# Gate projection and convolution-state row export of the even mixer, respread over the PE array's four 32-column groups

A Trainium2 kernel in raw Bass, reviewed for correctness before it was run.

## The reference

~~~python
import jax, jax.numpy as jnp
from jax import lax
import numpy as np
D_MODEL = 1024
BATCH = 1
SEQ = 256
DEPTH = 2
DEC_BATCH = 8
DEC_SEQ = 1
PAST_LEN = 2048
PAGE_SIZE = 128
N_EVEN = (DEPTH + 1) // 2
N_ODD = DEPTH // 2
MIX_A = D_MODEL // 2
MIX_B = D_MODEL - MIX_A
HG_HEAD_DIM = 128
HG_HEADS = MIX_A // HG_HEAD_DIM
GDN_HEAD_DIM = 128
GDN_HEADS = MIX_B // GDN_HEAD_DIM
GDN_CONV = 4
POOL_WINDOWS = (2, 4, 8, 16)
POOL_GROUPS = len(POOL_WINDOWS)
POOL_GROUP_DIM = D_MODEL // POOL_GROUPS
POOL_BUF = max(POOL_WINDOWS) - 1
D_FF = ((8 * D_MODEL // 3 + 127) // 128) * 128
IN_EVEN = 4 * MIX_A + 4 * MIX_B + 2 * GDN_HEADS
HG_CHUNK = 32
GDN_CHUNK = 64
EPS = 1e-6
kernel_name = 'hybrid_hgrn2_gdn_pool_decoder_step'
def rmsnorm(x, w):
    xf = x.astype(jnp.float32)
    y = xf * lax.rsqrt(jnp.mean(xf * xf, axis=-1, keepdims=True) + EPS)
    return (y * w.astype(jnp.float32)).astype(x.dtype)
def l2norm(t):
    return t * lax.rsqrt(jnp.sum(t * t, axis=-1, keepdims=True) + EPS)
def swiglu(h, wg, wu, wd):
    return (jax.nn.silu(h @ wg) * (h @ wu)) @ wd
def _chunks(t, c):
    b, T = t.shape[:2]
    n = -(-T // c)
    t = jnp.pad(t, [(0, 0), (0, n * c - T)] + [(0, 0)] * (t.ndim - 2))
    return jnp.moveaxis(t.reshape((b, n, c) + t.shape[2:]), 1, 0)
def _unchunks(o, T):
    n, b, c = o.shape[:3]
    return jnp.moveaxis(o, 0, 1).reshape((b, n * c) + o.shape[3:])[:, :T]
def hgrn2_recurrence(q, k, v, logg, s0):
    T = q.shape[1]
    c = min(HG_CHUNK, T)
    causal = jnp.tril(jnp.ones((c, c), dtype=bool))
    def step(s, inp):
        qc, kc, vc, gc = inp
        b = jnp.cumsum(gc, axis=1)
        diff = b[:, :, None] - b[:, None, :]
        dec = jnp.exp(jnp.where(causal[None, :, :, None, None], diff, -jnp.inf))
        att = jnp.einsum('bthk,btshk,bshk->bhts', qc, dec, kc)
        o = (jnp.einsum('bhts,bshv->bthv', att, vc)
             + jnp.einsum('bthk,bhkv->bthv', qc * jnp.exp(b), s))
        bl = b[:, -1]
        s = (jnp.exp(bl)[..., None] * s
             + jnp.einsum('bshk,bshv->bhkv', kc * jnp.exp(bl[:, None] - b), vc))
        return s, o
    xs = (_chunks(q, c), _chunks(k, c), _chunks(v, c), _chunks(logg, c))
    s, o = lax.scan(step, s0, xs)
    return _unchunks(o, T), s
def gated_delta_recurrence(q, k, v, g, beta, s0):
    T = q.shape[1]
    c = min(GDN_CHUNK, T)
    dv = v.shape[-1]
    incl = jnp.tril(jnp.ones((c, c), dtype=bool))
    strict = jnp.tril(jnp.ones((c, c), dtype=bool), -1)
    eye = jnp.eye(c, dtype=jnp.float32)
    def step(s, inp):
        qc, kc, vc, gc, bc = inp
        b = jnp.cumsum(gc, axis=1)
        bh = jnp.swapaxes(b, 1, 2)
        diff = bh[..., :, None] - bh[..., None, :]
        L = jnp.exp(jnp.where(incl, diff, -jnp.inf))
        kb = kc * bc[..., None]
        akk = jnp.where(strict, jnp.einsum('bthk,bshk->bhts', kb, kc) * L, 0.0)
        rhs = jnp.concatenate([vc * bc[..., None], kb * jnp.exp(b)[..., None]], axis=-1)
        rhs = jnp.swapaxes(rhs, 1, 2)
        sol = lax.linalg.triangular_solve(eye + akk, rhs, left_side=True, lower=True,
                                          unit_diagonal=True)
        u, w = sol[..., :dv], sol[..., dv:]
        v_new = u - jnp.einsum('bhck,bhkv->bhcv', w, s)
        aqk = jnp.einsum('bthk,bshk->bhts', qc, kc) * L
        o = (jnp.einsum('bthk,bhkv->bhtv', qc * jnp.exp(b)[..., None], s)
             + jnp.einsum('bhts,bhsv->bhtv', aqk, v_new))
        bl = bh[..., -1]
        s = (jnp.exp(bl)[..., None, None] * s
             + jnp.einsum('bhs,bshk,bhsv->bhkv', jnp.exp(bl[..., None] - bh), kc, v_new))
        return s, jnp.swapaxes(o, 1, 2)
    xs = (_chunks(q, c), _chunks(k, c), _chunks(v, c), _chunks(g, c), _chunks(beta, c))
    s, o = lax.scan(step, s0, xs)
    return _unchunks(o, T), s
def even_mixer(h, s_hg, s_gdn, conv_buf, lb, w_in, hg_norm_w, conv_w, a_log, dt_bias,
               gdn_norm_w, w_out):
    f32 = jnp.float32
    B, T, _ = h.shape
    p = h @ w_in
    sizes = (MIX_A, MIX_A, MIX_A, MIX_A, 3 * MIX_B, MIX_B, GDN_HEADS, GDN_HEADS)
    idx = np.cumsum(sizes)[:-1].tolist()
    qa, fa, ia, oga, qkv, z, a, bb = jnp.split(p, idx, axis=-1)
    def heads(t, n):
        return t.reshape(B, T, n, -1)
    lb = lb.astype(f32)
    fa32 = fa.astype(f32)
    logg = jnp.logaddexp(jnp.log(lb), jnp.log1p(-lb) + jax.nn.log_sigmoid(fa32))
    k_a = (1.0 - lb) * jax.nn.sigmoid(-fa32)
    q_a = jax.nn.silu(qa.astype(f32)) * HG_HEAD_DIM ** -0.5
    o_a, s_hg_new = hgrn2_recurrence(heads(q_a, HG_HEADS), heads(k_a, HG_HEADS),
                                     heads(ia.astype(f32), HG_HEADS), heads(logg, HG_HEADS),
                                     s_hg.astype(f32))
    o_a = rmsnorm(o_a, hg_norm_w) * jax.nn.sigmoid(heads(oga.astype(f32), HG_HEADS))
    ext = jnp.concatenate([conv_buf.astype(qkv.dtype), qkv], axis=1)
    conv = lax.conv_general_dilated(ext, conv_w.astype(ext.dtype)[:, None, :], (1,), 'VALID',
                                    dimension_numbers=('NWC', 'WIO', 'NWC'),
                                    feature_group_count=3 * MIX_B)
    conv = jax.nn.silu(conv.astype(f32))
    qb, kb, vb = jnp.split(conv, 3, axis=-1)
    qb = l2norm(heads(qb, GDN_HEADS)) * GDN_HEAD_DIM ** -0.5
    kb = l2norm(heads(kb, GDN_HEADS))
    g = -jnp.exp(a_log.astype(f32)) * jax.nn.softplus(a.astype(f32) + dt_bias.astype(f32))
    beta = jax.nn.sigmoid(bb.astype(f32))
    o_b, s_gdn_new = gated_delta_recurrence(qb, kb, heads(vb, GDN_HEADS), g, beta,
                                            s_gdn.astype(f32))
    o_b = rmsnorm(o_b, gdn_norm_w) * jax.nn.silu(heads(z.astype(f32), GDN_HEADS))
    o = jnp.concatenate([o_a.reshape(B, T, MIX_A), o_b.reshape(B, T, MIX_B)], axis=-1)
    y = o.astype(h.dtype) @ w_out
    return (y, s_hg_new.astype(s_hg.dtype), s_gdn_new.astype(s_gdn.dtype),
            ext[:, -(GDN_CONV - 1):].astype(conv_buf.dtype))
def pool_mixer(h, buf, pos0, w_in, w_grp, scale):
    f32 = jnp.float32
    B, T, _ = h.shape
    u = h @ w_in
    ext = jnp.concatenate([buf.astype(u.dtype), u], axis=1)
    cs = jnp.pad(jnp.cumsum(ext.astype(f32), axis=1), ((0, 0), (1, 0), (0, 0)))
    pos = pos0 + jnp.arange(T)
    o0 = POOL_BUF + 1
    diffs = []
    for gi, w in enumerate(POOL_WINDOWS):
        sl = slice(gi * POOL_GROUP_DIM, (gi + 1) * POOL_GROUP_DIM)
        win = cs[:, o0:o0 + T, sl] - cs[:, o0 - w:o0 - w + T, sl]
        cnt = jnp.minimum(pos + 1, w).astype(f32)[None, :, None]
        diffs.append(win / cnt - u[..., sl].astype(f32))
    d = jnp.stack(diffs, axis=2)
    y = jnp.einsum('btgc,gcd->btgd', d, w_grp.astype(f32)).reshape(B, T, D_MODEL)
    y = y * scale.astype(f32)
    return y.astype(h.dtype), ext[:, -POOL_BUF:].astype(buf.dtype)
def trunk(x, s_hg, s_gdn, s_conv, s_pool, pos0, prm):
    lb_all = jnp.cumsum(jax.nn.softmax(prm['hgrn_lb'].astype(jnp.float32), axis=0), axis=0)
    lb_all = lb_all - lb_all[:1]
    new_hg, new_gdn, new_conv, new_pool = [], [], [], []
    for li in range(DEPTH):
        x = x + 0.5 * swiglu(rmsnorm(x, prm['norm_ffn1'][li]), prm['ffn1_w_gate'][li],
                             prm['ffn1_w_up'][li], prm['ffn1_w_down'][li])
        h = rmsnorm(x, prm['norm_mix'][li])
        if li % 2 == 0:
            e = li // 2
            y, a, b, c = even_mixer(h, s_hg[e], s_gdn[e], s_conv[e], lb_all[e],
                                    prm['w_in_even'][e], prm['hgrn_norm_w'][e],
                                    prm['gdn_conv_w'][e], prm['gdn_a_log'][e],
                                    prm['gdn_dt_bias'][e], prm['gdn_norm_w'][e],
                                    prm['w_out_even'][e])
            new_hg.append(a)
            new_gdn.append(b)
            new_conv.append(c)
        else:
            o = li // 2
            y, pb = pool_mixer(h, s_pool[o], pos0, prm['pool_w_in'][o], prm['pool_w_group'][o],
                               prm['pool_scale'][o])
            new_pool.append(pb)
        x = x + y
        x = x + 0.5 * swiglu(rmsnorm(x, prm['norm_ffn2'][li]), prm['ffn2_w_gate'][li],
                             prm['ffn2_w_up'][li], prm['ffn2_w_down'][li])
    y = rmsnorm(x, prm['final_norm'])
    return y, jnp.stack(new_hg), jnp.stack(new_gdn), jnp.stack(new_conv), jnp.stack(new_pool)
def setup_inputs(seed: int = 0) -> dict:
    key = jax.random.key(seed)
    ks = jax.random.split(key, 32)
    f32 = jnp.float32
    def nrm(i, shape, s):
        return jax.random.normal(ks[i], shape, f32) * s
    dt = jnp.exp(jax.random.uniform(ks[10], (N_EVEN, GDN_HEADS), f32,
                                    np.log(1e-3).astype(np.float32), np.log(1e-1).astype(np.float32)))
    return {
        'x_prompt': nrm(0, (BATCH, SEQ, D_MODEL), 1.0),
        'x_sample': nrm(1, (DEC_BATCH, DEC_SEQ, D_MODEL), 1.0),
        'state_hgrn': nrm(2, (N_EVEN, DEC_BATCH, HG_HEADS, HG_HEAD_DIM, HG_HEAD_DIM), 0.5),
        'state_gdn': nrm(3, (N_EVEN, DEC_BATCH, GDN_HEADS, GDN_HEAD_DIM, GDN_HEAD_DIM), 0.1),
        'state_gdn_conv': nrm(4, (N_EVEN, DEC_BATCH, GDN_CONV - 1, 3 * MIX_B), 1.0),
        'state_pool': nrm(5, (N_ODD, DEC_BATCH, POOL_BUF, D_MODEL), 1.0),
        'hgrn_lb': 1.0 + nrm(6, (N_EVEN, MIX_A), 0.1),
        'w_in_even': nrm(7, (N_EVEN, D_MODEL, IN_EVEN), D_MODEL ** -0.5),
        'hgrn_norm_w': 1.0 + nrm(8, (N_EVEN, HG_HEAD_DIM), 0.05),
        'gdn_conv_w': nrm(9, (N_EVEN, GDN_CONV, 3 * MIX_B), 0.5),
        'gdn_a_log': jnp.log(jax.random.uniform(ks[11], (N_EVEN, GDN_HEADS), f32, 1.0, 16.0)),
        'gdn_dt_bias': dt + jnp.log(-jnp.expm1(-dt)),
        'gdn_norm_w': 1.0 + nrm(12, (N_EVEN, GDN_HEAD_DIM), 0.05),
        'w_out_even': nrm(13, (N_EVEN, D_MODEL, D_MODEL), D_MODEL ** -0.5),
        'pool_w_in': nrm(14, (N_ODD, D_MODEL, D_MODEL), D_MODEL ** -0.5),
        'pool_w_group': nrm(15, (N_ODD, POOL_GROUPS, POOL_GROUP_DIM, POOL_GROUP_DIM),
                            POOL_GROUP_DIM ** -0.5),
        'pool_scale': 1.0 + nrm(16, (N_ODD, D_MODEL), 0.1),
        'norm_ffn1': 1.0 + nrm(17, (DEPTH, D_MODEL), 0.05),
        'ffn1_w_gate': nrm(18, (DEPTH, D_MODEL, D_FF), D_MODEL ** -0.5),
        'ffn1_w_up': nrm(19, (DEPTH, D_MODEL, D_FF), D_MODEL ** -0.5),
        'ffn1_w_down': nrm(20, (DEPTH, D_FF, D_MODEL), D_FF ** -0.5),
        'norm_mix': 1.0 + nrm(21, (DEPTH, D_MODEL), 0.05),
        'norm_ffn2': 1.0 + nrm(22, (DEPTH, D_MODEL), 0.05),
        'ffn2_w_gate': nrm(23, (DEPTH, D_MODEL, D_FF), D_MODEL ** -0.5),
        'ffn2_w_up': nrm(24, (DEPTH, D_MODEL, D_FF), D_MODEL ** -0.5),
        'ffn2_w_down': nrm(25, (DEPTH, D_FF, D_MODEL), D_FF ** -0.5),
        'final_norm': 1.0 + nrm(26, (D_MODEL,), 0.05),
    }
def reference(x_prompt, x_sample, state_hgrn, state_gdn, state_gdn_conv, state_pool,
              hgrn_lb, w_in_even, hgrn_norm_w, gdn_conv_w, gdn_a_log, gdn_dt_bias, gdn_norm_w,
              w_out_even, pool_w_in, pool_w_group, pool_scale, norm_ffn1, ffn1_w_gate, ffn1_w_up,
              ffn1_w_down, norm_mix, norm_ffn2, ffn2_w_gate, ffn2_w_up, ffn2_w_down, final_norm):
    prm = dict(hgrn_lb=hgrn_lb, w_in_even=w_in_even, hgrn_norm_w=hgrn_norm_w,
               gdn_conv_w=gdn_conv_w, gdn_a_log=gdn_a_log, gdn_dt_bias=gdn_dt_bias,
               gdn_norm_w=gdn_norm_w, w_out_even=w_out_even, pool_w_in=pool_w_in,
               pool_w_group=pool_w_group, pool_scale=pool_scale, norm_ffn1=norm_ffn1,
               ffn1_w_gate=ffn1_w_gate, ffn1_w_up=ffn1_w_up, ffn1_w_down=ffn1_w_down,
               norm_mix=norm_mix, norm_ffn2=norm_ffn2, ffn2_w_gate=ffn2_w_gate,
               ffn2_w_up=ffn2_w_up, ffn2_w_down=ffn2_w_down, final_norm=final_norm)
    bp = x_prompt.shape[0]
    z_hg = jnp.zeros((N_EVEN, bp) + state_hgrn.shape[2:], state_hgrn.dtype)
    z_gdn = jnp.zeros((N_EVEN, bp) + state_gdn.shape[2:], state_gdn.dtype)
    z_conv = jnp.zeros((N_EVEN, bp) + state_gdn_conv.shape[2:], state_gdn_conv.dtype)
    z_pool = jnp.zeros((N_ODD, bp) + state_pool.shape[2:], state_pool.dtype)
    y_prompt, hg_p, gdn_p, conv_p, pool_p = trunk(x_prompt, z_hg, z_gdn, z_conv, z_pool, 0, prm)
    y_sample, hg_s, gdn_s, conv_s, pool_s = trunk(x_sample, state_hgrn, state_gdn, state_gdn_conv,
                                                  state_pool, PAST_LEN, prm)
    return (y_prompt, y_sample, hg_p, gdn_p, conv_p, pool_p, hg_s, gdn_s, conv_s, pool_s)
_drawn_inputs = setup_inputs
def setup_inputs(seed=0):
    import zlib
    import numpy as np
    out = dict(_drawn_inputs(seed))
    spreads = {}
    factors = {'hgrn_norm_w': 3.109, 'gdn_norm_w': 2.975, 'norm_ffn2': 3.9, 'pool_scale': 3.165}
    for name, (base, spread) in spreads.items():
        noise = np.random.default_rng([zlib.crc32(name.encode()), seed]).standard_normal(out[name].shape)
        drawn = base * np.exp(spread * noise) if base else spread * noise
        out[name] = __import__('jax').numpy.asarray(drawn.astype(out[name].dtype))
    for name, factor in factors.items():
        out[name] = (out[name] * factor).astype(out[name].dtype)
    return out
~~~

## The kernel before

This version passed the check below.

Parts that the change does not touch are left out, as marked.

~~~python
from contextlib import ExitStack
import numpy as np
import concourse.bass as bass
from concourse import mybir
F32 = mybir.dt.float32
F32R = mybir.dt.float32r
BF16 = mybir.dt.bfloat16
U16 = mybir.dt.uint16
ALU = mybir.AluOpType
ACT = mybir.ActivationFunctionType
P = 128
EPS = 1e-6
PROMPT, NSAMP = 256, 8
TOK = PROMPT + NSAMP
CH = PROMPT // P
D, DFF = 1024, 2816
KD, KF = D // P, DFF // P
BLK = 256
NB = DFF // BLK
HEADS, DH = 4, 128
MIX = D // 2
CONV = 4
CT = 3 * MIX // P
WINDOWS = (2, 4, 8, 16)
PBUF = max(WINDOWS) - 1
PAD = PBUF + 1
LEVELS = 7
SLOT = 1024
WARM, HOLD = 13, 8
RAW, SPL = 4, 4
LEAD = SPL - 1
READ = {1: 4, 2: 5, 4: 6, 5: 7}
GROUPS = (3, 2, 1, 0)
ORDER5 = (6, 7, 4, 5, 2, 3, 0, 1)
SUMB = (7, 5, 7, 7, 0, 2, 0)
POOLED = (5, 7, 8, 8, 7, 8, 7)
FFN_SLOTS = NB * 4 + KF
PROJ = [10, 11, 8, 9, 12, 13, 2, 3, 0, 1, 4, 5, 6, 7, 14, 15]
WO = [(0, 0), (1, 0), (0, 1), (1, 1), (2, 0), (2, 1), (3, 0), (3, 1)]
S_FFN = [0, FFN_SLOTS + 40, 2 * FFN_SLOTS + 40, 3 * FFN_SLOTS + 48]
S_PROJ = FFN_SLOTS
S_WOUT = S_PROJ + 32
S_PIN = 3 * FFN_SLOTS + 40
TOTAL = 4 * FFN_SLOTS + 48
assert S_PIN + 8 == S_FFN[3] and S_FFN[3] + FFN_SLOTS == TOTAL
C_NORM, C_SCALE, C_CONV, C_HGN, C_GDN, NPAR = 0, 56, 64, 112, 113, 114
def build(nc, A, O_):
    (x_prompt, x_sample, state_hgrn, state_gdn, state_conv, state_pool, w_in, hgn, conv_w, a_log,
     dt_bias, gdn_n, w_out, pool_in, pool_grp, pool_scale, n_ffn1, f1g, f1u, f1d, n_mix, n_ffn2, f2g, f2u,
     f2d, n_fin) = A
    (y_prompt, y_sample, hg_p, gdn_p, conv_p, pool_p, hg_s, gdn_s, conv_s, pool_s) = O_
    FFN_W = [(f1g[0], f1u[0], f1d[0]), (f2g[0], f2u[0], f2d[0]),
             (f1g[1], f1u[1], f1d[1]), (f2g[1], f2u[1], f2d[1])]
    FFN_NORM = [0, 2, 3, 5]
    ctx = ExitStack()
    with ctx:
        def sb(name, shape, dt=F32, on=None):
            return (on or ctx).enter_context(nc.sbuf_tensor(name, shape, dt))
        def sem(name):
            return ctx.enter_context(nc.semaphore(name))
        raw = sb("raw", [P, RAW, SLOT])
        w_hi = sb("w_hi", [P, SPL, SLOT], F32R)
        w_lo = sb("w_lo", [P, SPL, SLOT], F32R)
        x = sb("x", [P, KD, TOK])
        hn = sb("hn", [P, KD, TOK])
        rstd = sb("rstd", [P, TOK])
        ident = sb("ident", [P, P])
        mean_w = sb("mean_w", [P, P])
        ones = sb("ones", [P, P])
        upper = sb("upper", [P, P])
        strict = sb("strict", [P, P])
        lvl = sb("lvl", [P, 2 * LEVELS + 1, P], BF16)
        par = sb("par", [P, NPAR])
        eps = sb("eps", [P, 1])
        WAB = sb("WAB", [P, KD, 8])
        SEL = sb("SEL", [P, 4, NSAMP])
        ab8 = sb("ab8", [8, 8])
        with ExitStack() as ffn_space:
            x_hi = sb("x_hi", [P, KD, TOK], F32R, ffn_space)
            x_lo = sb("x_lo", [P, KD, TOK], F32R, ffn_space)
            a_hi = sb("a_hi", [P, KF, TOK], F32R, ffn_space)
            a_lo = sb("a_lo", [P, KF, TOK], F32R, ffn_space)
            sg = sb("sg", [P, 2, TOK], on=ffn_space)
            pr = sb("pr", [P, 2, TOK], on=ffn_space)
        XH = sb("XH", [P, KD * TOK])
        XL = sb("XL", [P, KD * TOK])
        HS1, HS2, TOTS = XL[:, 0:512], XL[:, 512:1024], XL[:, 1024:2048]
        PT = sb("PT", [P, 32, TOK])
        C = sb("C", [P, CT, TOK])
        O = sb("O", [P, KD, TOK])
        DEC = sb("DEC", [P, 8, P])
        AT = sb("AT", [P, 8, P])
        with ExitStack() as xw_space:
            xw_hi = sb("xw_hi", [P, KD, TOK], F32R, xw_space)
            xw_lo = sb("xw_lo", [P, KD, TOK], F32R, xw_space)
        TU = sb("TU", [P, 16, P])
        T = TU[:, 0:8, :]
        U = TU[:, 8:16, :]
        CROW = TU[:, :, :].rearrange("p i n -> p (i n)")[:, 0:CT * P]
        XVK = sb("XVK", [P, 24, P])
        X = XVK[:, 0:8, :]
        VT = XVK[:, 8:16, :]
        KT = XVK[:, 16:24, :]
        VN = sb("VN", [P, 8, P])
        KTf = KT.rearrange("p i n -> p (i n)")
        QK4 = KTf[:, 128:256].rearrange("p (h bh bl m) -> p h bh bl m", h=4, bh=2, bl=4)
        READS = KTf[:, 256:768]
        HQ4 = KTf[:, 768:896].rearrange("p (y z bh bl m) -> p y z bh bl m", y=2, z=2, bh=2, bl=4)
        HREADS = (KTf[:, 896:1024], KTf[:, 0:128])
        QE = sb("QE", [P, 4, P])
        S1 = sb("S1", [P, 4, P])
        S2 = sb("S2", [P, 4, P])
        PTf = PT[:, :, :].rearrange("p a b -> p (a b)")
        QP, KS = PTf[:, 16 * TOK:16 * TOK + 1024], PTf[:, 16 * TOK + 1024:16 * TOK + 2048]
        ATT = PTf[:, 16 * TOK + 2048:16 * TOK + 3072].rearrange("p (i n) -> p i n", n=P)
        HVT = PTf[:, 0:1024].rearrange("p (i n) -> p i n", n=P)
        HKT = PTf[:, 1024:2048].rearrange("p (i n) -> p i n", n=P)
        GG = sb("GG", [P, 4, TOK])
        SBUFS = sb("SBUFS", [P, 2, NSAMP, P])
# ... lines 120 to 122 left out
                    .rearrange("p (b n) -> p b n", n=P)
            if j in (4, 5):
                return XH[:, (j - 4) * 1024:(j - 3) * 1024].rearrange("p (b n) -> p b n", n=P)
            return SBUFS[:, j % 2]
        RN = sb("RN", [P, TOK])
        part_sel = sb("part_sel", [P, 48])
        qscale = sb("qscale", [P, 1])
        RN2 = sb("RN2", [P, TOK])
        KVH = sb("KVH", [P, 2, 32], F32R)
        KV3 = sb("KV3", [P, 2, 3, 32])
        KM = sb("KM", [96, HEADS, P], F32R)
        VM = sb("VM", [96, NSAMP, P], F32R)
        fold = sb("fold", [96, 32])
        headm = sb("headm", [96, HEADS])
        diagm = sb("diagm", [96, NSAMP])
        WV = sb("WV", [P, 5, 32])
        CB = sb("CB", [P, CT, 24])
        SMALL = sb("SMALL", [P, 384])
        cnt = sb("cnt", [P, 4, 16])
        rinv = sb("rinv", [P, 3])
        GB = XVK[0:8, :, :].rearrange("p i n -> p (i n)")[:, 0:8 * TOK].rearrange("p (a t) -> p a t", a=8)
        ROWS2 = O[:, :, :].rearrange("p a b -> p (a b)")
        PBUFR = SBUFS[:, :, :, :].rearrange("p a b n -> p (a b n)")
        ps = ctx.enter_context(nc.psum_tensor("ps", [P, 8, 512], F32))
        psA = ps[:, 4:6, :].rearrange("p b (i n) -> p (b i) n", n=P)
# ... lines 148 to 170 left out
        block = ctx.enter_context(nc.Block())
        rstd2 = rstd[:, :].unsqueeze(1).broadcast_to([P, 2, TOK])
        def group_w(half):
            return (DEC, AT)[half][:, :, :].rearrange("p a b -> p (a b)").rearrange("p (a n) -> p a n", n=256)
# ... lines 175 to 241 left out
        def even_scalar(act, tick, link, norm, root):
            A = nc.scalar
# ... lines 244 to 255 left out
            act.wait_ge(st("conv_hist_T"), 1)
            A.copy(CB[:, :, :], ps[:, 6, 0:CT * 24].rearrange("p (c r) -> p c r", c=CT)).then_inc(st("conv_hist"), 1)
            tap0(4)
            slots(6, 7)
            act.wait_ge(st("gate_rows"), 1)
            A.activation(GB[:, 6, :], GB[:, 7, :], ACT.Sigmoid).then_inc(st("gate_act"), 1)
            link(A.activation(GB[:, 1, :], GB[:, 0, :], ACT.Abs))
            link(A.activation(GB[:, 3, :], GB[:, 1, :], ACT.Exp, scale=-1.0))
            slots(7, 8)
            A.activation(ab8[:, 2:3], ab8[:, 1:2], ACT.Exp)
            A.activation(GB[:, 4, :], GB[:, 3, :], ACT.Ln, bias=1.0).then_inc(st("gate_act"), 1)
            slots(8, 10)
            tap0(0)
# ... lines 269 to 333 left out
            gates = [lambda: A.activation(PT[:, 12:16, :], PT[:, 12:16, :], ACT.Sigmoid),
                     lambda: A.activation(PT[:, 28:32, :], PT[:, 28:32, :], ACT.Silu).then_inc(st("gates"), 1)]
            def read_rows(y):
                act.wait_ge(st("samp_read"), y + 2)
# ... lines 338 to 372 left out
            samples_stored(act, (2, 3))
            A.copy(O[:, 0:4, 0:PROMPT], psC.rearrange("p (h c) t -> p h (c t)", h=4)).then_inc(st("o_copied"), 1)
            act.wait_ge(st("o_copied"), 1)
            act.wait_ge(st("so"), 2)
# ... lines 377 to 386 left out
            act.wait_ge(st("norm_ss"), 3)
            A.activation(RN2[:, :], ps[:, 6, 0:TOK], ACT.Sqrt, bias=eps[:, 0:1], scale=1.0 / DH).then_inc(st("norm_root"), 1)
            samples_stored(act, (4, 5))
            for k in range(KD):
# ... lines 391 to 410 left out
        def _(act):
# ... lines 412 to 427 left out
            def scaled(n, d):
                out = parts(n)[0][:, d, :] if n < 6 else XH[:, d * TOK:(d + 1) * TOK]
                nc.scalar.activation(out, x[:, d, :], ACT.Identity,
                                     scale=par[:, 8 * n + d:8 * n + d + 1]).then_inc(xwhi_done, 1)
            def norm(n, tiles=range(KD)):
                for z in tiles:
# ... lines 434 to 436 left out
            def root(n):
                act.wait_ge(ss_done, n + 1)
                nc.scalar.activation(rstd[:, :], ps[:, sum_bank(n), 0:TOK], ACT.Sqrt, bias=eps[:, 0:1]).then_inc(root_done, 1)
            def ffn(n):
                s0, b0 = S_FFN[n], NB * n
# ... lines 442 to 485 left out
            act.wait_ge(st("par_T"), 1)
            nc.scalar.copy(par[:, 0:C_CONV], ps[:, 0, TOK:TOK + C_CONV]).then_inc(st("par_ok"), 1)
            act.wait_ge(st("par_ok"), 1)
            act.wait_ge(const_done, 2)
# ... lines 490 to 504 left out
            act.wait_ge(st("par_T"), 2)
            nc.scalar.copy(par[:, C_CONV:NPAR], ps[:, 4, C_CONV:NPAR]).then_inc(st("par_ok"), 1)
            ffn(0)
            even_scalar(act, tick, link, norm, root)
# ... lines 509 to 522 left out
        def even_vector(dve, tick, link, residual, weighted, root_inverse):
            V = nc.vector
# ... lines 525 to 529 left out
            def tap(c0, j):
                back = CONV - 1 - j
                for c in range(c0, c0 + 4):
                    w = C_CONV + j * CT + c
                    ins = V.scalar_tensor_tensor(C[:, c, back:PROMPT], PT[:, 16 + c, 0:PROMPT - back],
                                                 par[:, w:w + 1], C[:, c, back:PROMPT], ALU.mult, ALU.add)
                return ins
            def evac(n):
                dve.wait_ge(used, S_PROJ + 2 * n + 2)
                b, z = PROJ[n], 2 * ((n + 1) % 2)
                V.tensor_tensor(PT[:, 2 * b:2 * b + 2, :], ps[:, z:z + 2, 0:TOK], rstd2, ALU.mult)\
                    .then_inc(p_ready, 1)
            slots(0, 2)
            root_inverse(1)
            evac(0)
            dve.wait_ge(st("ab_in"), 48)
            V.tensor_tensor(WAB[:, :, :], WAB[:, :, :], par[:, 8:16].unsqueeze(2).broadcast_to([P, KD, 8]), ALU.mult)\
                .then_inc(st("wab"), 1)
            slots(2, 4)
            evac(1)
            slots(4, 6)
            dve.wait_ge(st("tap0"), 1)
            link(tap(4, 2))
            dve.wait_ge(st("gb_mm"), 1)
            dve.wait_ge(st("consts"), 2)
            link(V.tensor_tensor(GB[:, 7, :], ps[0:8, 7, 0:TOK], rstd[0:8, :], ALU.mult))
            V.tensor_scalar(GB[:, 0, :], GB[:, 7, :], ab8[:, 0:1], None, ALU.add).then_inc(st("gate_rows"), 1)
            dve.wait_ge(st("gate_rows"), 1)
            link(V.tensor_scalar(GB[:, 2, :], GB[:, 0, :], 0.0, None, ALU.max))
            slots(6, 7)
            link(tap(4, 1))
            slots(7, 8)
            tap(4, 0)
            dve.wait_ge(st("gate_act"), 2)
            link(V.tensor_tensor(GB[:, 2, :], GB[:, 2, :], GB[:, 4, :], ALU.add))
            V.tensor_scalar(GB[:, 5, :], GB[:, 2, :], ab8[:, 2:3], -1.0, ALU.mult, ALU.mult).then_inc(st("gate_rows"), 1)
            slots(8, 9)
            dve.wait_ge(st("tap0"), 2)
            link(tap(0, 2))
            slots(9, 10)
            link(tap(0, 1))
            slots(10, 11)
# ... lines 572 to 575 left out
            def wall(j):
                return par[:, C_CONV + j * CT:C_CONV + (j + 1) * CT].unsqueeze(2).broadcast_to([P, CT, NSAMP])
            cs = C[:, :, PROMPT:TOK]
            hist = CB[:, :, :].rearrange("p c (b r) -> p c b r", r=CONV - 1)
            tmp = SMALL[:, 256:256 + CT * NSAMP].rearrange("p (c b) -> p c b", c=CT)
            link(V.tensor_tensor(cs, PT[:, 16:28, PROMPT:TOK], wall(CONV - 1), ALU.mult))
            for j in range(CONV - 1):
                link(V.tensor_tensor(tmp, hist[:, :, :, j], wall(j), ALU.mult))
                ins = V.tensor_tensor(cs, cs, tmp, ALU.add)
                if j < CONV - 2:
                    link(ins)
            ins.then_inc(st("conv"), 1)
            dve.wait_ge(st("conv"), 1)
            dve.wait_ge(st("gate_rows"), 2)
            dve.wait_ge(st("gate_act"), 1)
            for y in range(2):
                ins = V.tensor_tensor(SMALL[0:8, 256 + 32 * y:288 + 32 * y].rearrange("p (h b) -> p h b", h=4),
                                      GB[:, 5 + y, PROMPT:TOK].unsqueeze(1).broadcast_to([8, 4, NSAMP]),
                                      ident[0:8, 4 * y:4 * y + 4].unsqueeze(2).broadcast_to([8, 4, NSAMP]), ALU.mult)
            ins.then_inc(st("gate_rows"), 1)
            slots(13, 14)
            dve.wait_ge(st("crow_T"), 1)
            V.tensor_copy(CROW[0:11, :].rearrange("p (b n) -> p b n", n=512), ps[0:11, 4:7, :]).then_inc(st("crow"), 1)
            slots(14, 15)
            dve.wait_ge(st("tap0"), 3)
            link(tap(8, 2))
            slots(15, 16)
            link(tap(8, 1))
            tap(8, 0).then_inc(st("conv"), 1)
            dve.wait_ge(st("gb_tok"), 1)
            tokv = SMALL[:, 0:32].rearrange("p (c y j) -> p c y j", c=2, y=2)
            beta = SMALL[:, 56:64]
            V.tensor_copy(beta.rearrange("p (c h) -> p c h", c=2), tokv[:, :, 1, 4:8])
            link(V.tensor_scalar(SMALL[:, 72:80].rearrange("p (c h) -> p c h", c=2), tokv[:, :, 1, 4:8], -1.0,
                                 None, ALU.mult))
# ... lines 611 to 614 left out
            for i in range(8):
                ins = V.tensor_scalar(DEC[:, i, :], psA[:, i, :], SMALL[:, 40 + i:41 + i], 0.0, ALU.add, ALU.min)
            ins.then_inc(st("dec_diff"), 1)
            slots(16, 18)
# ... lines 619 to 623 left out
            link(V.tensor_copy(SMALL[:, 80:88], DEC[:, :, P - 1]))
            link(V.tensor_tensor(AT[:, :, :], DEC[:, :, :], strict[:, :].unsqueeze(1).broadcast_to([P, 8, P]),
                                 ALU.mult))
            link(V.tensor_tensor(DEC[:, :, :], DEC[:, :, :], upper[:, :].unsqueeze(1).broadcast_to([P, 8, P]),
                                 ALU.mult))
            for y, t0 in ((0, 4), (1, 0)):
# ... lines 630 to 645 left out
            V.tensor_tensor(QE[:, :, :], QE[:, :, :], C[:, 0:4, P:2 * P], ALU.mult).then_inc(st("gdn_in"), 1)
            smp = slice(PROMPT, TOK)
            def hb(ap):
                return ap.rearrange("p (h b) -> p h b", h=4)
# ... lines 650 to 652 left out
            for bh in range(2):
                for y in range(2):
                    ins = V.tensor_copy(QK4[:, :, bh, :, 2 * bh + y],
                                        C[:, 4 * y:4 * y + 4, PROMPT + 4 * bh:PROMPT + 4 * bh + 4])
            ins.then_inc(st("qk4"), 1)
            rd = ps[:, 6, :].rearrange("p (h bl m) -> p h bl m", h=4, bl=4)[:, :, :, 0:4]\
# ... lines 659 to 662 left out
            def kv_parts(y, keys, values):
# ... lines 664 to 667 left out
                k3, v3 = KV3[:, 0], KV3[:, 1]
                V.tensor_copy(k3[:, 0:2, :], hi[:, 0, :].unsqueeze(1).broadcast_to([P, 2, 32]))
                V.tensor_copy(v3[:, 0:3:2, :], hi[:, 1, :].unsqueeze(1).broadcast_to([P, 2, 32]))
                V.tensor_tensor(hb(k3[:, 2, :]), keys, hb(hi[:, 0, :]), ALU.subtract)
                V.tensor_tensor(hb(v3[:, 1, :]), values, hb(hi[:, 1, :]), ALU.subtract).then_inc(st("kv3"), 1)
            def kv_rows(y):
                dve.wait_ge(st("kv_T"), y + 1)
                if y:
                    dve.wait_ge(st("samp_outer"), 4)
                V.tensor_tensor(KM[:, :, :], ps[0:96, 7, 256:384].unsqueeze(1).broadcast_to([96, HEADS, P]),
                                headm[:, :].unsqueeze(2).broadcast_to([96, HEADS, P]), ALU.mult)
                V.tensor_tensor(VM[:, :, :], ps[0:96, 7, 384:512].unsqueeze(1).broadcast_to([96, NSAMP, P]),
                                diagm[:, :].unsqueeze(2).broadcast_to([96, NSAMP, P]), ALU.mult)\
                    .then_inc(st("kv_rows"), 1)
            idb = ident[:, :].unsqueeze(1).broadcast_to([P, 8, P])
            def mask(m):
                return lvl[:, m, :].bitcast(U16).unsqueeze(1).broadcast_to([P, 8, P])
            dve.wait_ge(st("conv_rows_out"), 32)
            V.tensor_copy(T[:, :, :], idb)
            slots(26, 27)
            link(V.tensor_copy(U[:, :, :], idb))
            slots(27, 28)
            dve.wait_ge(st("gdn_in"), 1)
            V.copy_predicated(U[:, :, :], mask(0), AT[:, :, :])
            slots(28, 29)
            dve.wait_ge(st("tiles_T"), 2)
            V.copy_predicated(T[:, :, :], mask(LEVELS), psA).then_inc(st("inv_tc"), 1)
            dve.wait_ge(st("tok_T"), 1)
            dve.wait_ge(st("gb_rows_mm"), 1)
            V.memset(X[:, :, :], 0.0).then_inc(st("inv"), 1)
# ... lines 698 to 721 left out
            slots(31, 32)
            g = GG[:, :, 0:PROMPT]
            tots = []
            def level_update(l):
# ... lines 726 to 755 left out
            def new_state(j):
                dve.wait_ge(st("samp_dec"), j + 1)
                dve.wait_ge(st("samp_outer"), j + 1)
                V.tensor_tensor(SV(j), SV(j), psD, ALU.add).then_inc(st("samp_new"), 1)
            kv_rows(0)
            for r in range(LEVELS + 1):
# ... lines 762 to 798 left out
            link(V.tensor_tensor(hb(WV[:, 4, :]), hb(ps[:, 7, 160:192]), PT[:, 8:12, smp], ALU.mult))
            V.tensor_tensor(O[:, 4:8, smp], hb(rdq), hb(WV[:, 2, :]), ALU.add).then_inc(st("so"), 1)
            V.tensor_tensor(O[:, 0:4, smp], hb(SMALL[:, 256:288]), hb(WV[:, 4, :]), ALU.add).then_inc(st("so"), 1)
            totc = tots[-1].rearrange("p (h c) -> p h c", h=4)[:, :, 1:2].broadcast_to([P, 4, P])
            hs1v, hs2v = [a.rearrange("p (h n) -> p h n", h=4) for a in (HS1, HS2)]
# ... lines 804 to 806 left out
            dve.wait_ge(st("hs_mm"), 2)
            V.tensor_tensor(HS2, HS2, ps[:, 3, :], ALU.add).then_inc(st("hs2"), 1)
            dve.wait_ge(st("s1_mm"), 2)
            dve.wait_ge(st("ebt"), 1)
# ... lines 811 to 837 left out
            dve.wait_ge(st("s2_mm"), 1)
            V.tensor_tensor(S2[:, :, :], S2[:, :, :], psB[:, 4:8, :], ALU.add).then_inc(st("s2"), 1)
            gated(1)
            def out_ended(d):
# ... lines 842 to 852 left out
        def odd_vector(dve, tick, link, residual, root_inverse):
            V = nc.vector
            W = PAD + TOK
# ... lines 856 to 899 left out
        def _(dve):
# ... lines 901 to 930 left out
            def root_inverse(n):
                dve.wait_ge(root_done, n + 1)
                nc.vector.reciprocal(rstd[:, :], rstd[:, :]).then_inc(rstd_done, 1)
                dve.wait_ge(rstd_done, n + 1)
            def ffn(n):
# ... lines 936 to 943 left out
                def factor(b, i=None):
                    dve.wait_ge(silu_done, v(b + 1, i, 2))
                    nc.vector.tensor_tensor(sg[:, :, :], sg[:, :, :], rstd2, ALU.mult).then_inc(sg_done, 1)
                def prod(b, i=None):
                    dve.wait_ge(sg_done, v(b + 1, i, 2))
                    dve.wait_ge(used, v(s0 + 4 * (b - b0) + 4, i, 8))
                    st4 = 4 * ((b - b0 + (n == 3)) % 2) + 2
                    nc.vector.tensor_tensor(pr[:, :, :], sg[:, :, :], ps[:, st4:st4 + 2, 0:TOK], ALU.mult)\
                        .then_inc(prod_done, 1)
                def lo_a(b, i=None):
                    dve.wait_ge(ahi_done, v(b + 1, i, 2))
                    f = 2 * (b - b0) if i is None else i * 4 + 2 * (b - b0)
                    nc.vector.tensor_tensor(a_lo[:, bass.ds(f, 2), :], pr[:, :, :],
                                            a_hi[:, bass.ds(f, 2), :].bitcast(F32), ALU.subtract)\
                        .then_inc(alo_done, 1)
# ... lines 959 to 985 left out
                dve.wait_ge(alo_done, b0 + NB)
                with dve.Fori(0, 2 if n < 3 else 1) as i:
                    for f in range(5, 13):
                        tick(s1 + f, i)
                for f in range(13, KF - 1 if n == 3 else 13):
                    tick(s1 + f)
                residual(0.5, lambda d: (res_done, 7 * n + d + 1) if d < KD - 1 else (used, s1 + KF), FFN_NORM[n] + 1)
                tick(s1 + KF - 1)
            nc.vector.memset(mean_w[:, :], 1.0 / D).then_inc(const_done, 1)
            nc.vector.memset(eps[:, :], EPS)
            nc.vector.memset(ones[:, :], 1.0).then_inc(const_done, 1)
            dve.wait_ge(st("consts"), 1)
            link(nc.vector.tensor_tensor(fold[:, :], ident[0:96, 0:32], ident[0:96, 32:64], ALU.add))
            link(nc.vector.tensor_tensor(fold[:, :], fold[:, :], ident[0:96, 64:96], ALU.add))
            f3 = fold[:, :].rearrange("p (h b) -> p h b", h=4)
            nc.vector.tensor_tensor(headm[:, :], f3[:, :, 0], f3[:, :, 1], ALU.add)
            link(nc.vector.tensor_tensor(diagm[:, :], f3[:, 0, :], f3[:, 1, :], ALU.add))
            for b in range(2, NSAMP):
                if b < 4:
                    nc.vector.tensor_tensor(diagm[:, :], diagm[:, :], f3[:, b, :], ALU.add)
                ins = nc.vector.tensor_tensor(headm[:, :], headm[:, :], f3[:, :, b], ALU.add)
                if b < NSAMP - 1:
                    link(ins)
            for gi, w in enumerate(WINDOWS):
                link(nc.vector.memset(cnt[:, gi, :], 1.0 / w))
                for t in range(w - 1):
                    ins = nc.vector.memset(cnt[:, gi, t:t + 1], 1.0 / (t + 1))
                link(ins)
            for z in range(0, KD, 2):
                dve.wait_ge(x_T, z + 1)
                nc.vector.tensor_copy(x[:, z, :], ps[:, z, 0:TOK]).then_inc(x_done, 2)
            dve.wait_ge(x_done, 8)
            dve.wait_ge(st("par_ok"), 1)
            weighted(0, 0)
            for y in range(2):
                dve.wait_ge(*((hi_done, 1) if y else (st("hi_half"), 1)))
                nc.vector.tensor_tensor(w_lo[:, 0, y * 512:(y + 1) * 512], raw[:, 0, y * 512:(y + 1) * 512],
                                        w_hi[:, 0, y * 512:(y + 1) * 512].bitcast(F32), ALU.subtract)\
                    .then_inc(lo_done if y else st("lo_half"), 1)
# ... lines 1025 to 1038 left out
            dve.wait_ge(st("root_T"), 1)
            nc.vector.reciprocal(rinv[:, 0:2], ps[:, 1, 0:2])
            nc.vector.reciprocal(rinv[0:NSAMP, 2:3], ps[0:NSAMP, 1, 2:3]).then_inc(rstd_done, 1)
            dve.wait_ge(rstd_done, 7)
            dve.wait_ge(st("y_T"), 2)
            nc.vector.tensor_scalar(PTf[:, D:2 * D].rearrange("p (a b) -> p a b", a=2), ps[:, 4:6, :], rinv[:, 1:2],
                                    None, ALU.mult).then_inc(st("y_ok1"), 1)
        def even_tensor(pe, mm, three, blk_slot, first_slots, xw_slot):
            tr = nc.tensor.transpose
            first_slots(S_PROJ, 2, 1)
            for q in range(2):
# ... lines 1050 to 1054 left out
                        pe.wait_ge(p_ready, n - 1)
                    blk_slot(S_PROJ + q, q % 2, 2 * ((n + 1) % 2))
            ch = [(c, h) for c in range(2) for h in range(4)]
            hc = [(h, c) for h in range(4) for c in range(2)]
            slots(4, 6)
            pe.wait_ge(st("consts"), 2)
            pe.wait_ge(st("hist_in"), 16)
            for c in range(CT):
                ins = tr(ps[:, 6, c * 24:(c + 1) * 24], ROWS2[0:24, c * P:(c + 1) * P], ident[0:24, 0:24])
            ins.then_inc(st("conv_hist_T"), 1)
            pe.wait_ge(st("wab"), 1)
            for k in range(KD):
                ins = mm(ps[0:8, 7, 0:TOK], WAB[:, k, :], x[:, k, :], start=k == 0, stop=k == KD - 1)
            ins.then_inc(st("gb_mm"), 1)
            slots(6, 14)
            pe.wait_ge(p_ready, 6)
            pe.wait_ge(st("conv_hist"), 1)
            for c in range(CT):
                ins = tr(ps[0:11, 4 + c // 4, c % 4 * P:(c % 4 + 1) * P], PT[:, 16 + c, PROMPT - 3:TOK], ident[:, :])
            ins.then_inc(st("crow_T"), 1)
            slots(14, 16)
            pe.wait_ge(st("gate_act"), 1)
            pe.wait_ge(st("gate_rows"), 2)
            pe.wait_ge(st("crow"), 1)
            for c in range(2):
                for y, row in ((0, 5), (1, 6)):
                    ins = tr(ps[:, 6, 16 * c + 8 * y:16 * c + 8 * y + 8], GB[:, row, c * P:(c + 1) * P], ident[0:8, 0:8])
            ins.then_inc(st("tok_T"), 1)
            pe.wait_ge(st("gate_rows"), 3)
            mm(ps[:, 7, 0:64], ones[0:8, :], SMALL[0:8, 256:320], start=True, stop=True).then_inc(st("gb_rows_mm"), 1)
            slots(16, 17)
# ... lines 1086 to 1089 left out
            for i, (c, h) in enumerate(ch):
                ins = mm(psA[:, i, :], gt[:, c, 0, h:h + 1].broadcast_to([P, P]), upper[:, :], start=True, stop=True)
            ins.then_inc(st("cum_mm"), 1)
            pe.wait_ge(st("norm_sq"), 1)
# ... lines 1094 to 1105 left out
            for y, t0 in ((0, 4), (1, 0)):
                if y:
                    pe.wait_ge(st("qk_n"), 1)
                for h in range(4):
                    rows, one = slice(32 * h, 32 * h + 32), 32 * h + 4 * t0
                    ins = mm(ps[:, 4 + h, 0:TOK], ident[rows, one:one + 1].broadcast_to([32, P]), RN[rows, :],
                             start=True, stop=True)
                ins.then_inc(st("norm_bc"), 1)
# ... lines 1114 to 1171 left out
            for r in range(LEVELS + 1):
# ... lines 1173 to 1189 left out
                if r in (4, 7):
                    y = r // 7
                    pe.wait_ge(st("read_rows"), y + 2)
                    tr(ps[:, 6, 256 + y * P:256 + (y + 1) * P], HREADS[y], ident[:, :]).then_inc(st("read_T"), 1)
                if inverse:
                    pe.wait_ge(st("inv_xc"), r)
# ... lines 1196 to 1310 left out
        def odd_tensor(pe, mm, three, first_slots, xw_slot):
            tr = nc.tensor.transpose
            W = PAD + TOK
# ... lines 1314 to 1345 left out
        def _(pe):
# ... lines 1347 to 1380 left out
            def opening(banks):
# ... lines 1382 to 1391 left out
                pe.wait_ge(st("conv_par_in"), 16 * 3)
                nc.tensor.transpose(ps[:, 4, 0:NPAR], prow[0:NPAR, :], ident[0:NPAR, 0:NPAR]).then_inc(st("par_T"), 1)
                xw_slot(2, 0, banks + 2)
                norm(0)
# ... lines 1396 to 1462 left out
            pe.wait_ge(x_done, 2)
            nc.tensor.transpose(ps[:, 0, TOK:TOK + C_CONV], prow[0:C_CONV, :], ident[0:C_CONV, 0:C_CONV])\
                .then_inc(st("par_T"), 1)
            pe.wait_ge(const_done, 2)
# ... lines 1467 to 1475 left out
            def back(c, half):
                n = P if c < CH else NSAMP
                for d in range(4 * half, 4 * half + 4):
                    ins = nc.tensor.transpose(ps[0:n, 2 + 2 * c + half, d % 4 * P:(d % 4 + 1) * P],
                                              XH[:, d * TOK + c * P:d * TOK + c * P + n], ident[:, :])
                return ins
            pe.wait_ge(xwhi_done, 8 * 6 + 4)
# ... lines 1483 to 1491 left out
            for c in range(3):
                n = P if c < CH else NSAMP
                ins = mm(ps[0:n, 1, c:c + 1], rstd[0:1, c * P:c * P + n], ones[0:1, 0:1], start=True, stop=True)
            ins.then_inc(st("root_T"), 1)
            for c in range(1, 3):
                back(c, 1).then_inc(st("y_T"), 1)
        @block.gpsimd
        def _(pool):
            G = nc.gpsimd
            n_chain = [0]
            def link(ins):
                n_chain[0] += 1
                ins.then_inc(pool_chain, 1)
                pool.wait_ge(pool_chain, n_chain[0])
            link(G.memset(ident[:, :], 0.0))
            G.affine_select(out=ident[:, :], in_=ident[:, :], compare_op=ALU.not_equal, fill=1.0, base=0,
                            pattern=[[-1, P]], channel_multiplier=1).then_inc(st("consts"), 1)
            pool.dma_start(prow[C_CONV:C_HGN, :], conv_w[0].rearrange("j (c p) -> (j c) p", p=P))\
                .then_inc(st("conv_par_in"), 16)
            pool.dma_start(prow[C_HGN:C_HGN + 1, :], hgn).then_inc(st("conv_par_in"), 16)
            pool.dma_start(prow[C_GDN:C_GDN + 1, :], gdn_n).then_inc(st("conv_par_in"), 16)
            link(G.memset(ab8[:, :], 0.0))
            pool.dma_start(ab8[0:4, 0:1], dt_bias.rearrange("a h -> h a")).then_inc(st("ab_in"), 16)
            pool.dma_start(ab8[0:4, 1:2], a_log.rearrange("a h -> h a")).then_inc(st("ab_in"), 16)
            pool.dma_start(WAB[:, :, :], w_in[0, :, 4096:4104].rearrange("(k p) n -> p k n", p=P))\
                .then_inc(st("ab_in"), 16)
            def sum_squares(n):
                acc = hn[:, tile_of(n, 0), :]
                pool.wait_ge(sq_done, 8 * n + 1)
                for z in range(1, POOLED[n]):
                    pool.wait_ge(sq_done, 8 * n + z + 1)
                    ins = G.tensor_tensor(acc, acc, hn[:, tile_of(n, z), :], ALU.add)
                    if z < POOLED[n] - 1:
                        link(ins)
                ins.then_inc(pooled, 1)
            sum_squares(0)
            G.memset(upper[:, :], 1.0)
# ... lines 1529 to 1533 left out
            G.memset(lvl[:, 0:2 * LEVELS, :], 0.0)
            link(G.tensor_copy(lvl[:, 2 * LEVELS, :], ident[:, :]))
            for l in range(LEVELS):
                h = 1 << l
# ... lines 1538 to 1561 left out
            def store(dst, src):
                outs[0] += 16
                pool.dma_start(dst, src).then_inc(st("stored"), 16)
            store(conv_s[0, :, 0:CONV - 2, :], state_conv[0, :, 1:CONV - 1, :])
            store(pool_s[0, :, 0:PBUF - 1, :], state_pool[0, :, 1:PBUF, :])
            sum_squares(1)
            pool.wait_ge(x_done, 8 * 2)
            pool.dma_start(ROWS2[0:24, 0:CT * P], state_conv[0].rearrange("b r n -> (b r) n"))\
                .then_inc(st("hist_in"), 16)
            link(G.memset(part_sel[:, :], 0.0))
# ... lines 1572 to 1574 left out
                src = (state_gdn if j < 4 else state_hgrn)[0, :, j % 4]
                pool.dma_start(SV(j), src.rearrange("b k v -> k b v")).then_inc(st(f"samp_in{j if j < 6 else j - 6}"), 16)
            pool.wait_ge(used, S_PROJ + 3)
            load_state(0)
            pool.wait_ge(used, S_PROJ + 7)
            load_state(1)
            pool.wait_ge(used, S_PROJ + 11)
            pool.wait_ge(st("conv_hist_T"), 1)
            load_state(2)
            G.memset(KTf[:, 128:256], 0.0).then_inc(st("qk_zero"), 1)
            G.memset(KTf[:, 768:896], 0.0).then_inc(st("qk_zero"), 1)
            pool.wait_ge(st("crow"), 1)
            pool.dma_start(conv_p[0, 0], CROW[0:3, :]).then_inc(st("conv_rows_out"), 16)
            pool.dma_start(conv_s[0, :, CONV - 2, :], CROW[3:11, :]).then_inc(st("conv_rows_out"), 16)
            load_state(3)
            pool.wait_ge(used, S_PROJ + 32)
            load_state(4)
            load_state(5)
            for j in range(8):
                pool.wait_ge(st("samp_new"), j + 1)
                dst = (gdn_s if j < 4 else hg_s)[0, :, j % 4]
                pool.dma_start(dst.rearrange("b k v -> k b v"), SV(j)).then_inc(st(f"samp_out{j if j < 6 else j - 6}"), 16)
                if 1 <= j <= 2:
                    pool.wait_ge(st(f"samp_out{j - 1}"), 16)
                    load_state(j + 5)
            pool.wait_ge(st("hs2"), 1)
# ... lines 1601 to 1620 left out
_INS = ["x_prompt", "x_sample", "state_hgrn", "state_gdn", "state_gdn_conv", "state_pool", "w_in_even",
# ... lines 1622 to 1624 left out
_OUTS = [(1, PROMPT, D), (NSAMP, 1, D), (1, 1, HEADS, DH, DH), (1, 1, HEADS, DH, DH), (1, 1, CONV - 1, 3 * MIX),
         (1, 1, PBUF, D), (1, NSAMP, HEADS, DH, DH), (1, NSAMP, HEADS, DH, DH), (1, NSAMP, CONV - 1, 3 * MIX),
         (1, NSAMP, PBUF, D)]
def kernel(**inputs):
# ... lines 1629 to 1632 left out
    for name in _INS:
        a = np.ascontiguousarray(inputs[name])
        arrays[f"in_{name}"] = a
        ins.append(nc.dram_tensor(f"in_{name}", a.shape, mybir.dt.from_np(a.dtype), kind="ExternalInput").ap())
    for i, shape in enumerate(_OUTS):
        outs.append(nc.dram_tensor(f"out_{i}", shape, F32, kind="ExternalOutput").ap())
# ... lines 1639 to 1642 left out
~~~

## The change

The change shortens two narrow TensorE and VectorE stages in the even mixer. The eight-column a/b gate projection now accumulates as four 32-wide partial products, one per PSUM quadrant; these are scaled by `rstd` into `RN2` and summed by a small matmul against `fold`. The last three prompt rows and eight sample rows of the qkv projection go to four partition groups of one PSUM bank, so one 384-column copy replaces a 1536-column one. Eight DMAs then store them to `conv_p` and `conv_s`.

~~~diff
--- before.py
+++ after.py
@@ -71,9 +71,9 @@
         strict = sb("strict", [P, P])
         lvl = sb("lvl", [P, 2 * LEVELS + 1, P], BF16)
         par = sb("par", [P, NPAR])
         eps = sb("eps", [P, 1])
-        WAB = sb("WAB", [P, KD, 8])
+        WAB = sb("WAB", [P, KD, 32])
         SEL = sb("SEL", [P, 4, NSAMP])
         ab8 = sb("ab8", [8, 8])
         with ExitStack() as ffn_space:
             x_hi = sb("x_hi", [P, KD, TOK], F32R, ffn_space)
@@ -95,9 +95,9 @@
             xw_lo = sb("xw_lo", [P, KD, TOK], F32R, xw_space)
         TU = sb("TU", [P, 16, P])
         T = TU[:, 0:8, :]
         U = TU[:, 8:16, :]
-        CROW = TU[:, :, :].rearrange("p i n -> p (i n)")[:, 0:CT * P]
+        CROW = TU[:, 0:3, :].rearrange("p i n -> p (i n)")
         XVK = sb("XVK", [P, 24, P])
         X = XVK[:, 0:8, :]
         VT = XVK[:, 8:16, :]
         KT = XVK[:, 16:24, :]
@@ -131,9 +131,9 @@
         KVH = sb("KVH", [P, 2, 32], F32R)
         KV3 = sb("KV3", [P, 2, 3, 32])
         KM = sb("KM", [96, HEADS, P], F32R)
         VM = sb("VM", [96, NSAMP, P], F32R)
-        fold = sb("fold", [96, 32])
+        fold = sb("fold", [P, 32])
         headm = sb("headm", [96, HEADS])
         diagm = sb("diagm", [96, NSAMP])
         WV = sb("WV", [P, 5, 32])
         CB = sb("CB", [P, CT, 24])
@@ -542,22 +542,24 @@
             slots(0, 2)
             root_inverse(1)
             evac(0)
             dve.wait_ge(st("ab_in"), 48)
-            V.tensor_tensor(WAB[:, :, :], WAB[:, :, :], par[:, 8:16].unsqueeze(2).broadcast_to([P, KD, 8]), ALU.mult)\
+            V.tensor_tensor(WAB[:, :, 0:8], WAB[:, :, 0:8], par[:, 8:16].unsqueeze(2).broadcast_to([P, KD, 8]), ALU.mult)\
                 .then_inc(st("wab"), 1)
             slots(2, 4)
             evac(1)
             slots(4, 6)
             dve.wait_ge(st("tap0"), 1)
             link(tap(4, 2))
             dve.wait_ge(st("gb_mm"), 1)
+            V.tensor_tensor(RN2[:, :], ps[:, 7, 0:TOK], rstd[:, :], ALU.mult).then_inc(st("gb_parts"), 1)
+            slots(6, 7)
+            dve.wait_ge(st("gb_mm"), 2)
             dve.wait_ge(st("consts"), 2)
-            link(V.tensor_tensor(GB[:, 7, :], ps[0:8, 7, 0:TOK], rstd[0:8, :], ALU.mult))
-            V.tensor_scalar(GB[:, 0, :], GB[:, 7, :], ab8[:, 0:1], None, ALU.add).then_inc(st("gate_rows"), 1)
+            V.tensor_copy(GB[:, 7, :], ps[0:8, 7, 0:TOK])
+            V.tensor_scalar(GB[:, 0, :], ps[0:8, 7, 0:TOK], ab8[:, 0:1], None, ALU.add).then_inc(st("gate_rows"), 1)
             dve.wait_ge(st("gate_rows"), 1)
             link(V.tensor_scalar(GB[:, 2, :], GB[:, 0, :], 0.0, None, ALU.max))
-            slots(6, 7)
             link(tap(4, 1))
             slots(7, 8)
             tap(4, 0)
             dve.wait_ge(st("gate_act"), 2)
@@ -594,9 +596,9 @@
                                       ident[0:8, 4 * y:4 * y + 4].unsqueeze(2).broadcast_to([8, 4, NSAMP]), ALU.mult)
             ins.then_inc(st("gate_rows"), 1)
             slots(13, 14)
             dve.wait_ge(st("crow_T"), 1)
-            V.tensor_copy(CROW[0:11, :].rearrange("p (b n) -> p b n", n=512), ps[0:11, 4:7, :]).then_inc(st("crow"), 1)
+            V.tensor_copy(CROW, ps[:, 4, 0:384]).then_inc(st("crow"), 1)
             slots(14, 15)
             dve.wait_ge(st("tap0"), 3)
             link(tap(8, 2))
             slots(15, 16)
@@ -681,9 +683,9 @@
                     .then_inc(st("kv_rows"), 1)
             idb = ident[:, :].unsqueeze(1).broadcast_to([P, 8, P])
             def mask(m):
                 return lvl[:, m, :].bitcast(U16).unsqueeze(1).broadcast_to([P, 8, P])
-            dve.wait_ge(st("conv_rows_out"), 32)
+            dve.wait_ge(st("conv_rows_out"), 128)
             V.tensor_copy(T[:, :, :], idb)
             slots(26, 27)
             link(V.tensor_copy(U[:, :, :], idb))
             slots(27, 28)
@@ -994,11 +996,12 @@
             nc.vector.memset(mean_w[:, :], 1.0 / D).then_inc(const_done, 1)
             nc.vector.memset(eps[:, :], EPS)
             nc.vector.memset(ones[:, :], 1.0).then_inc(const_done, 1)
             dve.wait_ge(st("consts"), 1)
-            link(nc.vector.tensor_tensor(fold[:, :], ident[0:96, 0:32], ident[0:96, 32:64], ALU.add))
-            link(nc.vector.tensor_tensor(fold[:, :], fold[:, :], ident[0:96, 64:96], ALU.add))
-            f3 = fold[:, :].rearrange("p (h b) -> p h b", h=4)
+            link(nc.vector.tensor_tensor(fold[:, :], ident[:, 0:32], ident[:, 32:64], ALU.add))
+            link(nc.vector.tensor_tensor(fold[:, :], fold[:, :], ident[:, 64:96], ALU.add))
+            link(nc.vector.tensor_tensor(fold[:, :], fold[:, :], ident[:, 96:128], ALU.add))
+            f3 = fold[0:96, :].rearrange("p (h b) -> p h b", h=4)
             nc.vector.tensor_tensor(headm[:, :], f3[:, :, 0], f3[:, :, 1], ALU.add)
             link(nc.vector.tensor_tensor(diagm[:, :], f3[:, 0, :], f3[:, 1, :], ALU.add))
             for b in range(2, NSAMP):
                 if b < 4:
@@ -1063,15 +1066,21 @@
                 ins = tr(ps[:, 6, c * 24:(c + 1) * 24], ROWS2[0:24, c * P:(c + 1) * P], ident[0:24, 0:24])
             ins.then_inc(st("conv_hist_T"), 1)
             pe.wait_ge(st("wab"), 1)
             for k in range(KD):
-                ins = mm(ps[0:8, 7, 0:TOK], WAB[:, k, :], x[:, k, :], start=k == 0, stop=k == KD - 1)
+                j = 32 * (k % 4)
+                ins = mm(ps[j:j + 32, 7, 0:TOK], WAB[:, k, :], x[:, k, :], start=k < 4, stop=k > 3)
             ins.then_inc(st("gb_mm"), 1)
-            slots(6, 14)
+            slots(6, 7)
+            pe.wait_ge(st("gb_parts"), 1)
+            mm(ps[0:8, 7, 0:TOK], fold[:, 0:8], RN2[:, :], start=True, stop=True).then_inc(st("gb_mm"), 1)
+            slots(7, 14)
             pe.wait_ge(p_ready, 6)
             pe.wait_ge(st("conv_hist"), 1)
-            for c in range(CT):
-                ins = tr(ps[0:11, 4 + c // 4, c % 4 * P:(c % 4 + 1) * P], PT[:, 16 + c, PROMPT - 3:TOK], ident[:, :])
+            for r in range(3):
+                for j in range(4):
+                    ins = mm(ps[32 * j:32 * j + 11, 4, r * P:(r + 1) * P], PT[:, 16 + 3 * j + r, PROMPT - 3:TOK], ident[:, :],
+                             start=True, stop=True)
             ins.then_inc(st("crow_T"), 1)
             slots(14, 16)
             pe.wait_ge(st("gate_act"), 1)
             pe.wait_ge(st("gate_rows"), 2)
@@ -1512,9 +1521,10 @@
             pool.dma_start(prow[C_GDN:C_GDN + 1, :], gdn_n).then_inc(st("conv_par_in"), 16)
             link(G.memset(ab8[:, :], 0.0))
             pool.dma_start(ab8[0:4, 0:1], dt_bias.rearrange("a h -> h a")).then_inc(st("ab_in"), 16)
             pool.dma_start(ab8[0:4, 1:2], a_log.rearrange("a h -> h a")).then_inc(st("ab_in"), 16)
-            pool.dma_start(WAB[:, :, :], w_in[0, :, 4096:4104].rearrange("(k p) n -> p k n", p=P))\
+            link(G.memset(WAB[:, :, :], 0.0))
+            pool.dma_start(WAB[:, :, 0:8], w_in[0, :, 4096:4104].rearrange("(k p) n -> p k n", p=P))\
                 .then_inc(st("ab_in"), 16)
             def sum_squares(n):
                 acc = hn[:, tile_of(n, 0), :]
                 pool.wait_ge(sq_done, 8 * n + 1)
@@ -1583,10 +1593,12 @@
             load_state(2)
             G.memset(KTf[:, 128:256], 0.0).then_inc(st("qk_zero"), 1)
             G.memset(KTf[:, 768:896], 0.0).then_inc(st("qk_zero"), 1)
             pool.wait_ge(st("crow"), 1)
-            pool.dma_start(conv_p[0, 0], CROW[0:3, :]).then_inc(st("conv_rows_out"), 16)
-            pool.dma_start(conv_s[0, :, CONV - 2, :], CROW[3:11, :]).then_inc(st("conv_rows_out"), 16)
+            for j in range(4):
+                n = slice(384 * j, 384 * j + 384)
+                pool.dma_start(conv_p[0, 0, :, n], CROW[32 * j:32 * j + 3, :]).then_inc(st("conv_rows_out"), 16)
+                pool.dma_start(conv_s[0, :, CONV - 2, n], CROW[32 * j + 3:32 * j + 11, :]).then_inc(st("conv_rows_out"), 16)
             load_state(3)
             pool.wait_ge(used, S_PROJ + 32)
             load_state(4)
             load_state(5)
~~~

## The check

The check is the build for the chip, then a run in the instruction-level simulator with its race detector on. The run must end, and the outputs must be finite and agree with the reference within bounds. The ways it can end:

A. it passes
B. a data race: two accesses to the same memory (SBUF, PSUM or DRAM) that nothing orders, a PSUM bank conflict among them
C. a semaphore race: a wait that different increments can meet, or an increment or clear that is not ordered with a wait and can change what the wait sees
D. deadlock or hang: instructions wait on each other for ever, whether the build finds the cycle, the simulator stops, or the run times out
E. NaN or inf turns up in an output or on the way
F. wrong values: finite, but they differ from the reference by more than the check allows
G. a read of memory that was never written or still holds another tile's data, or an access out of bounds
H. the build refuses the kernel: no space, an operand or instruction that the hardware rules do not allow, or a check of the builder such as low-precision accumulation
I. the chip stops the program with an error

## The review, before the run

**PSUM bank 4, the CROW copy (least trusted).** The new matmuls write `ps[32 * j:32 * j + 11, 4, r * P:(r + 1) * P]`, which is 11 of every 32 partitions over columns 0–383. The evacuation is `V.tensor_copy(CROW, ps[:, 4, 0:384])`, which reads all 128 partitions. The earlier copy read exactly `ps[0:11, 4:7, :]`.

Partitions 11–31, 43–63, 75–95 and 107–127 (84 in all) therefore return whatever bank 4 held before. Columns 0–263 were filled on every partition by x transposes and FFN products, which use `0:TOK` with TOK = 264. The `par` transpose reaches only column 113. No visible earlier instruction writes bank 4 in columns 264–383; `psA` fills them only at `cum_mm`, after this copy.

A matmul with M = 11 leaves the data of its quadrant's other partitions untouched, as the Trainium skill's PSUM page says. So 84 × 120 words look never written, hence NaN in the simulator, and the copy writes them into `TU`. They do not reach an output: the DMAs take only rows 32j to 32j+10, and `T` is rewritten whole by `V.tensor_copy(T[:, :, :], idb)`. A finite check on instructions would still stop here. Only an unseen warm-up matmul into bank 4 beyond column 264 would close this.

**Gate matmuls, bank 7.** k = 0–3 start quadrants 0–3 and k = 4–7 accumulate into the same ones. The clear is per bank and quadrant (the same page), so no group clears another. All 32 columns of `WAB` are defined: `link(G.memset(WAB[:, :, 0:32]…` in effect covers columns 8–31 before the DMA is issued. DVE waits `ab_in` 48 and PE waits `wab`. All 128 partitions × 264 columns are written before the `RN2` read.

**Fold.** `fold[p, n]` is 1 where p mod 32 = n, now over four blocks. `fold[:, 0:8]` sums the four partials. For p < 96 the fourth addend is zero, so `headm` and `diagm` are unchanged. The fold matmul waits `gb_parts`, so it overwrites bank 7 only after DVE has read it. DVE then waits `gb_mm` 2. The next writer, `gb_rows_mm`, waits `gate_rows` 3.

**RN2.** DVE writes it, PE reads it after `gb_parts`. The visible later writer on ScalarE waits `norm_ss` 3, which PE raises afterwards. Safe.

**Deadlock.** DVE increments `gb_parts` before its `slots(6, 7)`. PE runs slot 6 before waiting on it, and that slot needs only `p_ready` 2 and work done three slots ahead. ScalarE runs its `slots(6, 7)` before waiting `gate_rows` 1. No cycle was found, assuming the hidden ticks share one index across engines.

**GB rows.** The unlinked copy into `GB[:, 7, :]` precedes the `tensor_scalar` that raises `gate_rows`; the kernel already relies on in-order completion this way with `eps`. Safe.

**Row mapping.** Tile c = 3j + r goes to group j, columns 128r, so channels 384j to 384j+383 match slice `n`. Six `p_ready` evacuations cover PT 16–27. A matmul with `ident` moving is the required transpose.

**Semaphores and DMA.** Eight stores × 16 = 128, matching `dve.wait_ge(st("conv_rows_out"), 128)` before `T` is rewritten. DRAM slices are disjoint from each other and from the row 0–1 store. `CROW` lies wholly in `T`, so `U` needs no extra wait.

**SBUF space.** `WAB` grows by 768 bytes per partition. Summing the visible allocations with overlays gives about 211,500 of about 212,800 bytes. It fits unless hidden allocations exceed about 1.3 KB.

**Column tiles at 96.** The sample-read layout `(h bl m)` with 32-wide `m` suggests the kernel already outputs at 32-partition offsets. Low build risk.

**Numerics.** The same fp32 sum in another order; no concern.

Chances: A 0.33, B 0.03, C 0.01, D 0.03, E 0.38, F 0.03, G 0.14, H 0.04, I 0.01.

Forecast: E

## The result

The version read memory that it had not written, or went out of bounds.

~~~text
RuntimeError: Attempt to read data for psum tensor ps (id: 1) accessed memory that's partially uninitialized
~~~

## Why

**The fault.** One changed read takes in PSUM words that no visible instruction has written:

`V.tensor_copy(CROW, ps[:, 4, 0:384]).then_inc(st("crow"), 1)`

Its source is filled by the new matmuls:

`ins = mm(ps[32 * j:32 * j + 11, 4, r * P:(r + 1) * P], PT[:, 16 + 3 * j + r, PROMPT - 3:TOK], ident[:, :],`

The stationary slice `PROMPT - 3:TOK` is 253 to 264, so each matmul has eleven output rows. With j from 0 to 3 they fill partitions 0–10, 32–42, 64–74 and 96–106, over columns 0–383. The copy reads all 128 partitions, so 84 partitions depend on what bank 4 held before.

Columns 0–263 were filled earlier. The opening reads `ps[:, z, 0:TOK]` for even z, bank 4 among them, and the version before passed. The `par` transpose reaches only column 113. `psA` spans banks 4 and 5 whole, but its matmuls come after `crow_T` in PE's program. That leaves columns 264–383 on 84 partitions: 84 × 120 = 10,080 of the 49,152 words read. This fits "partially uninitialized".

The version before read exactly what its transposes wrote: `ps[0:11, 4:7, :]`, eleven rows of three full banks.

**The other changed PSUM reads.** The multiply into `RN2` reads `ps[:, 7, 0:TOK]`. The gate matmuls k = 4–7 write all four 32-row quadrants over all 264 columns after the last start, so that read is covered. The two `GB` instructions read `ps[0:8, 7, 0:TOK]`, which the `fold` matmul has just written in full.

**Repair.** None is shown. One that keeps the single copy lets each matmul write its whole quadrant (not run):

- Use `TOK - 32:TOK` as the stationary slice and `ps[32 * j:32 * j + 32, 4, ...]` as the output.
- That slice begins at token 232. Prompt rows 253–255 then land on rows 21–23 of each group, and the eight sample rows on 24–31.
- The two stores must read `CROW[32 * j + 21:32 * j + 24, :]` and `CROW[32 * j + 24:32 * j + 32, :]`.

`evac` writes `PT` over all of `0:TOK`, so the wider operand is defined. Every word of the copy's source is then written, so this is a cure and not a silenced check.

Four copies of eleven rows each would also do (not run). They stream 4 × 384 = 1536 columns again, which gives back the columns that the change saved in this copy. The `WAB`, `fold` and `RN2` lines and the wait of 128 have nothing to do with the fault.

**Not settled.** The message names the tensor `ps`, but no instruction, bank or column. The exact set of unwritten words rests partly on lines left out above. Whether anything later in the version would fail is not known.

## On a chip

Probably no harm on a chip. The Trainium skill's page "PSUM — Partial Sum Buffer" says PSUM keeps what earlier kernels left and that a matmul leaves the inactive partitions' data untouched, so the copy would read stale values and raise no error. By the visible code those rows of `CROW` are never stored, and `V.tensor_copy(T[:, :, :], idb)` overwrites them, so here only the checker objects.

## The review in hindsight

The review found the cause. It named the `CROW` copy as least trusted, counted 84 partitions by 120 columns, and noted that the version before had read exactly `ps[0:11, 4:7, :]`.

It then chose the wrong letter at "84 × 120 words look never written, hence NaN in the simulator". That assumed the read goes through and the NaN is caught afterwards. The simulator follows which PSUM words are written and refuses the read itself, so the failure comes before any NaN can be copied into `TU`. The review's own words, "never written", are the wording of G, yet it gave G 0.14 and E 0.38. Its argument that the values reach no output bears on wrong values and does not help against a check on the read.

It also left A at 0.33 for a possible unseen warm-up matmul past column 264; as the other changed PSUM reads are covered, the run indicates that nothing filled all the words read.

One quotation was wrong: the changed line is `link(G.memset(WAB[:, :, :], 0.0))`, not the form with `0:32`. The conclusion drawn from it still holds.

## What to carry to other kernels

When narrow matmul outputs are spread over the 32-row groups and several evacuations become one wide copy, compare the copy's partitions and columns with the union of what the matmuls write. Gap rows between groups count as read even if nothing later uses them. Leftover data in the bank covers the gaps only as far as its earlier users' columns reached, here 264 of 384. Filling each group to its full 32 rows removes the gap rows; check then that the wider operand is itself defined.
